# A change to a kernel

A Trainium2 kernel in raw Bass. Each change is traced through the code before it is run; then its result is given, and at the end why.

## The inputs

From the reference program:

~~~python
D_MODEL = 1024
BATCH = 1
SEQ = 512
DEPTH = 1
HEAD_DIM = 64
NSA_HEADS = 8
NSA_KV_HEADS = 2
SWA_HEADS = 8
SWA_KV_HEADS = 2
N_HEADS = NSA_HEADS + SWA_HEADS
MIX_WIDTH = N_HEADS * HEAD_DIM
CMP_LEN = 32
CMP_STRIDE = 16
CMP_HIDDEN = 128
SEL_LEN = 64
N_SEL = 16
NSA_WINDOW = 512
NSA_Q_BLOCK = 64
SWA_WINDOW = 128
SWA_Q_BLOCK = 128
D_FF = 2816
CONV_W = 3
PLE_DIM = 256
RMS_EPS = 1e-6
NEG_INF = -1e30
FORCE_BONUS = 1e6
NSA_Q_W = NSA_HEADS * HEAD_DIM
NSA_KV_W = NSA_KV_HEADS * HEAD_DIM
NSA_GATE_W = 3 * NSA_HEADS
SWA_Q_W = SWA_HEADS * HEAD_DIM
SWA_KV_W = SWA_KV_HEADS * HEAD_DIM
IN_SPLITS = [NSA_Q_W] + [NSA_KV_W] * 6 + [NSA_GATE_W, SWA_Q_W, SWA_KV_W, SWA_KV_W]
IN_WIDTH = sum(IN_SPLITS)
IN_SPLIT_POINTS = [int(v) for v in np.cumsum(IN_SPLITS)[:-1]]
GRID_W = 64
NA_HEADS = 8
NA_HEAD_DIM = 64
NA_WIDTH = NA_HEADS * NA_HEAD_DIM
NA_ROWS = 8
NA_COLS = 16
RET_HEADS = 4
RET_QK_DIM = 64
RET_V_DIM = 2 * RET_QK_DIM
RET_QK_WIDTH = RET_HEADS * RET_QK_DIM
def setup_inputs(seed=0):
    out = dict(first_inputs(seed))
    for name, value in second_inputs(seed + 1).items():
        if name != "x":
            out[name + "_2"] = value
    return out
def setup_inputs(seed=0):
    import zlib
    import numpy as np
    out = dict(_drawn_inputs(seed))
    spreads = {}
    factors = {'cmp_pe_k': 8.0,
     'cmp_pe_v': 4.998,
     'attn_post_g': 3.182,
     'mlp_pre_g': 3.063,
     'conv_b': 8.0,
     'mlp_post_g': 4.633,
     'na_rpb_2': 200.0,
     'ret_norm_gain_2': 22.544,
     'norm_mix_2': 5.492,
     'norm_mlp_2': 14.252,
     'norm_final_2': 19.153}
    for name, (base, spread) in spreads.items():
        noise = np.random.default_rng([zlib.crc32(name.encode()), seed]).standard_normal(out[name].shape)
        drawn = base * np.exp(spread * noise) if base else spread * noise
        out[name] = __import__('jax').numpy.asarray(drawn.astype(out[name].dtype))
    for name, factor in factors.items():
        out[name] = (out[name] * factor).astype(out[name].dtype)
    return out
~~~

## The kernel

This version passes the check below. Parts that the changes do not touch are left out, as marked.

~~~python
from contextlib import ExitStack
import numpy as np
import concourse.bass as bass
from concourse import mybir
F32 = mybir.dt.float32
F32R = mybir.dt.float32r
ALU = mybir.AluOpType
ACT = mybir.ActivationFunctionType
AX = mybir.AxisListType
P = 128
T = 512
EPS = 1e-6
# ... lines 13 to 29 left out
    def add(name, n, cols, at=0):
# ... lines 31 to 75 left out
WHERE = {(name, k): i for i, (name, k, _) in enumerate(PIECES)}
# ... lines 77 to 81 left out
    def up(self, *keys, by=1):
        self.n += by
        for k in keys:
            self.value[k] = self.n
        return self.h, by
    def at(self, key):
        return self, self.value.get(key, 0) if Sig.counting else self.value[key]
# ... lines 89 to 92 left out
    def wait_ge(self, *marks):
        for sig, v in marks:
            if self.seen.get(sig, 0) < v:
                self.seen[sig] = v
                self.op.wait_ge(sig.h, v)
class Count:
    def then_inc(self, handle, by):
        return self
    def wait_ge(self, handle, v):
        return self
    def matmul(self, *a, **k):
        return self
    def transpose(self, *a, **k):
        return self
    def activation(self, *a, **k):
        return self
    def tensor_tensor(self, *a, **k):
        return self
# ... lines 111 to 126 left out
class Banks:
    def __init__(self, aps):
        self.aps, self.free, self.had, self.of, self.out = aps, list(range(8)), {}, {}, {}
    def again(self):
        self.free, self.had = list(range(8)), {}
    def take(self, key):
        b = self.free.pop(0)
        before = self.had.get(b)
        self.had[b], self.of[key] = key, b
        return self.aps[b], [s.at(k) for s, k in self.out.get(before, ())]
    def give(self, key):
        self.free.append(self.of[key])
    def ap(self, key):
        return self.aps[self.of.get(key, 0)]
    def read(self, key, *by):
        self.out[key] = by
# ... lines 143 to 165 left out
class Ring:
    def __init__(self, aps, keys):
        self.aps, self.place, self.out = aps, {k: i for i, k in enumerate(keys)}, {}
        self.keys = list(keys)
    def ap(self, key):
        return self.aps[self.place[key] % len(self.aps)]
    def read(self, key, *by):
        self.out[key] = by
    def before(self, key):
        i = self.place[key] - len(self.aps)
        return [s.at(k) for s, k in self.out.get(self.keys[i], ())] if i >= 0 else []
def build(nc, ins, out):
    ctx = ExitStack()
    with ctx:
        top = [nc.sbuf_base + (-nc.sbuf_base) % 64]
        def at(name, cols, dt, addr):
            return nc.alloc_sbuf_tensor_at(name, [P, cols], dt, offset=addr)
        def new(name, cols, dt=F32):
# ... lines 184 to 194 left out
        bank = Banks([ctx.enter_context(nc.psum_tensor(f"bank{i}", [P, 512], F32)) for i in range(8)])
        RAW = [new(f"raw{i}", 512) for i in range(NRAW)]
        W = [Pair(new(f"wh{i}", 512, F32R), new(f"wl{i}", 512, F32R)) for i in range(NW)]
        r_bc, r2_bc = new("r_bc", T), new("r2_bc", T)
# ... lines 199 to 201 left out
        ones = new("ones", P)
# ... lines 203 to 209 left out
        AH, AL = at("AH", 4096, F32R, aA), at("AL", 4096, F32R, aA + 16384)
        BH, BL = at("BH", 4096, F32R, aB), at("BL", 4096, F32R, aB + 16384)
        A = [Pair(AH[:, T * i:T * (i + 1)], AL[:, T * i:T * (i + 1)]) for i in range(8)]
        B = [Pair(BH[:, T * i:T * (i + 1)], BL[:, T * i:T * (i + 1)]) for i in range(8)]
# ... lines 214 to 239 left out
        X = new("X", 4096)
# ... lines 241 to 248 left out
        SILU = [at(f"silu{i}", T, F32, a_v2 + 2048 * i) for i in range(2)]
# ... lines 250 to 273 left out
        used = [0]
        def cols(n):
            a = used[0]
            used[0] += n
# ... lines 278 to 284 stand in the diff
        lg = cols(8)
        nsink = cols(8)
        M4 = [cols(4) for _ in range(6)]
        S4 = [cols(4) for _ in range(6)]
        g24 = cols(24)
# ... lines 290 to 297 left out
        g_pre, g_post, g_mpre, g_mpost, g2mix, g2mlp, g2fin = (cc(8) for _ in range(7))
# ... lines 299 to 304 left out
        def chunk(t, c):
            return t[:, T * c:T * (c + 1)]
# ... lines 307 to 324 left out
        tmp = Ring(a_tmp, tk)
# ... lines 326 to 329 left out
        s_mm = sem("s_mm")
# ... lines 331 to 333 left out
        s_st = sem("s_st")
# ... lines 335 to 341 left out
        s_fn = sem("s_fn")
        s_cp = sem("s_cp")
# ... lines 344 to 349 left out
        s_sv = sem("s_sv")
        s_rs = sem("s_rs")
        s_ad = sem("s_ad")
        s_dv = sem("s_dv")
        s_wlg = sem("s_wlg")
        s_xlg = sem("s_xlg")
        s_adg = sem("s_adg")
        s_gp = sem("s_gp")
# ... lines 358 to 369 left out
        s_out = sem("s_out")
# ... lines 371 to 414 left out
        def tensor(e):
# ... lines 416 to 424 left out
            def group(name, k, bs, keys, src, ready, ks, first, last):
                G = len(keys)
# ... lines 427 to 442 left out
            def product(name, k0, src, ready, ks, G, kpp, keys, mids=None, fresh=None):
                bs = [bank.take(key) for key in keys]
                n = len(ks)
                for s in range(0, n, kpp):
                    if mids is not None and s in mids:
                        mids[s]()
                    if fresh is not None and s == 0:
                        w, i = weights(name, k0)
                        x = src[ks[0]]
                        e.wait_ge(s_xh.at((fresh, ks[0])))
                        for g in range(G):
                            b, free = bs[g]
                            e.wait_ge(*free)
                            t.matmul(b[:, :], w.h[:, g * P:g * P + P], x.h, start=True, stop=False)
                        for g in range(G):
                            t.matmul(bs[g][0][:, :], w.l[:, g * P:g * P + P], x.h, start=False, stop=False)
                        e.wait_ge(ready(ks[0]))
                        for g in range(G):
                            m = t.matmul(bs[g][0][:, :], w.h[:, g * P:g * P + P], x.l, start=False, stop=False)
                        m.then_inc(*s_mm.up(("p", i)))
                    else:
                        group(name, k0 + s // kpp, bs, keys, src, ready, ks[s:s + kpp], s == 0, s + kpp == n)
# ... lines 465 to 498 left out
            def sums(key, src, *ready):
                b, free = bank.take(("st", key))
                e.wait_ge(*free, *ready)
                t.matmul(b[:, :], ones[:, :], src, start=True, stop=True).then_inc(*s_st.up(key))
                bank.give(("st", key))
# ... lines 504 to 688 left out
            def embedded(m):
                keys = [("e", 2 * m), ("e", 2 * m + 1)]
# ... lines 691 to 706 left out
            def x1(k):
                return s_xl.at(("x1", k))
            c0, g0 = 0, 0
            for gi, n in enumerate(FF1):
                for c in range(c0, c0 + n, 2):
                    keys = [("a", c), ("u", c), ("a", c + 1), ("u", c + 1)]
# ... lines 713 to 719 left out
                    elif c == 2:
                        keys = held + keys
# ... lines 722 to 738 left out
                for i in range(2):
                    keys = [("dn", gi, 4 * i + g) for g in range(4)]
# ... lines 741 to 750 left out
            for m in (0, 2):
# ... lines 752 to 764 left out
                for k in range(4):
                    for j in range(2):
# ... lines 767 to 770 left out
                        for h in range(2):
                            w, i = weights("w_pg", 4 * (m + h) + k)
                            for g in range(2):
# ... lines 774 to 781 left out
                                if done:
                                    d.then_inc(*s_mm.up(*done))
# ... lines 784 to 816 left out
            def variance(p):
# ... lines 818 to 823 left out
                m.then_inc(*s_st.up(("hv", p)))
                bank.give(("hv", p))
            def spread(h):
                b, free = bank.take(("hb", h))
                e.wait_ge(*free, s_rs.at(("hd", h)))
                t.matmul(b[:, :], ones[:, :], tmp.ap(("hd", h))[:, 0:T], start=True, stop=True).then_inc(*s_st.up(("hb", h)))
                bank.give(("hb", h))
            def x3s(k):
                return [x3(k)]
            def half_of(name, i, key):
                part(name, i, B, x3s, [4 * (i % 2) + k for k in range(4)], key, i % 2 == 0, i % 2 == 1)
                if i % 2:
                    bank.give(key)
            half_of("w_ret", 0, ("kq", 0))
            half_of("w_ret", 1, ("kq", 0))
# ... lines 839 to 846 stand in the diff
            s_part(0, 2)
            half_of("w_mid", 2, ("gate", 1))
            v_part(0, 1)
            s_part(0, 3)
            half_of("w_mid", 3, ("gate", 1))
            v_part(0, 2)
            half_of("w_naq", 0, ("naq", 0))
            v_part(0, 3)
            s_part(1, 0)
            half_of("w_naq", 1, ("naq", 0))
# ... lines 857 to 899 left out
            for s in range(10):
# ... lines 901 to 911 left out
                if s >= 2:
                    u = s - 2
                    c = slice(P * (u // 2), P * (u // 2) + P)
# ... lines 915 to 918 left out
                    turn(NA, ("na", s - 1), PP2[(s - 1) % 2])
                for name, i in FILL2.get(s, ()):
                    later.extend(na_part(name, i))
            for key in later:
# ... lines 923 to 940 stand in the diff
                    return s_xlg.at(("up", 8 * gi + k))
                for i in range(2):
                    keys = [("xd", gi, 4 * i + g) for g in range(4)]
                    if gi == 3 and i:
                        for g in range(4):
                            product("w_dn2", 56 + 2 * g, A, up_ready, range(8), 1, 4, [keys[g]])
                            bank.give(keys[g])
                        continue
                    product("w_dn2", 16 * gi + 8 * i, A, up_ready, range(8), 4, 1, keys)
                    for key in keys:
# ... lines 951 to 956 stand in the diff
            def hi(upto):
                while made[0] <= min(upto, N_PIECES - 1):
                    i = made[0]
                    made[0] += 1
                    n = PIECES[i][2]
                    e.wait_ge(s_raw[i % NRAW].at(i))
                    if i >= NW:
                        e.wait_ge(s_mm.at(("p", i - NW)))
                    a.activation(W[i % NW].h[:, 0:n], RAW[i % NRAW][:, 0:n], ACT.Copy).then_inc(*s_wh.up(i))
            def ahead(name, k, n):
                for i in range(n - 1):
                    hi(WHERE[name, k + i] + 4)
            def behind(name, k):
                hi(WHERE[name, k] + 4)
            def square(key, c, src, *ready):
                if c == 0:
                    e.wait_ge(*ready)
                    dst = {"n0": r_bc, "y1": r2_bc, "x1": r2_bc, "y2": r2_bc, "x3": r_bc, "x4": r_bc, "x5": r2_bc}[key]
                    if key == "x1":
                        e.wait_ge(s_st.at("y1"))
                    a.activation(dst[:, :], src, ACT.Square).then_inc(*s_sq.up((key, 0)))
                else:
                    e.wait_ge(*ready, *sqr.before((key, c)))
                    a.activation(sqr.ap((key, c))[:, 0:T], src, ACT.Square).then_inc(*s_sq.up((key, c)))
                    if key in ("y1", "y2", "x5") and c == 7:
                        sqr.read((key, c), (s_st, (key, "c", c)))
            def root(key):
                kr = (*key, "r") if key[0] == "hn" else (key[0], "r")
                r0, b = tmp.ap(kr), bank.ap(("st", key if key[0] == "hn" else key[0]))
                k = key if key[0] == "hn" else key[0]
                e.wait_ge(s_st.at(k), *tmp.before(kr), s_z.at("ones"))
# ... lines 988 to 996 stand in the diff
                e.wait_ge(s_st.at(("bk", key)))
                a.activation(dst[:, :], bank.ap(("bk", key))[:, :], ACT.Copy).then_inc(*s_cp.up(("r2", key)))
                if key == "x1":
                    bank.read(("bk", key), (s_cp, ("r2", key)))
            def e_out(c):
                e.wait_ge(s_mm.at(("o", ("e", c))))
                a.activation(EMB[c][:, :], bank.ap(("e", c))[:, :], ACT.Copy).then_inc(*s_cp.up(("e", c)))
                bank.read(("e", c), (s_cp, ("e", c)))
            def split(key, c, dst, src, scale, *ready):
                e.wait_ge(*ready)
                if scale is None:
                    a.activation(dst.h, src, ACT.Copy).then_inc(*s_xh.up((key, c)))
                else:
                    a.activation(dst.h, src, ACT.Copy, scale=scale).then_inc(*s_xh.up((key, c)))
            def doubled(key, g, t, n, dst, *ready):
                e.wait_ge(*ready)
                o = half(1 - g)
                a.activation(dst.h[half(g), 0:n], t[half(g), 0:n], ACT.Copy).then_inc(*s_qh.up((*key, g)))
                a.activation(dst.h[o, 0:n], t[half(g), 0:n], ACT.Copy).then_inc(*s_qh.up((*key, g, 2)))
            def stacked(key, g, t, dst, *ready):
                e.wait_ge(*ready)
                a.activation(dst[half(g), :], t[half(g), 0:T], ACT.Copy).then_inc(*s_qh.up((*key, g)))
            e.wait_ge(s_z.at("ones"))
# ... lines 1020 to 1028 left out
            def value(b):
                e.wait_ge(s_rs.at(("col", "n0")), s_mm.at(("o", ("w_vtok1", b))))
                a.activation(V1[b].h[:, :], bank.ap(("w_vtok1", b))[:, 0:384], ACT.Copy, scale=rcol[:, b:b + 1]).then_inc(*s_xh.up(("v1", b)))
            def gates_of(b):
                o = bank.ap(("w_vtok1", b))
                e.wait_ge(s_xl.at(("v1", b)))
                a.activation(gates[:, 24 * b:24 * b + 24], o[:, 384:408], ACT.Sigmoid, scale=rcol[:, b:b + 1]).then_inc(*s_fn.up(("gates", b)))
# ... lines 1036 to 1049 left out
            def pack(kv):
                t = tmp.ap(("pack", kv))
                e.wait_ge(s_sv.at(("pack", kv)))
# ... lines 1053 to 1057 left out
                m.then_inc(*s_cp.up(("pack", kv)))
# ... lines 1059 to 1104 left out
            def out_half(key, src, dst, g, ready):
                e.wait_ge(ready)
                a.activation(dst.h[half(g), :], src[half(g), :], ACT.Copy).then_inc(*s_xh.up(key))
            def filled(name, i):
                key, n = fill_info(name, i)
                if name == "w_o_swa":
                    e.wait_ge(s_mm.at(("o", key)))
                    if i >= 3:
                        e.wait_ge(piece("w_nsa", 15))
                    a.activation(ACC1[i][:, :], bank.ap(key)[:, :], ACT.Copy).then_inc(*s_cp.up(key))
# ... lines 1115 to 1120 left out
            for s in range(35):
# ... lines 1122 to 1139 left out
                if s == 8:
                    e.wait_ge(s_cm.at("vc"), s_z.at("zero"))
                    a.activation(VC.h[0:31, :], bank.ap(("vc",))[0:31, 0:128], ACT.Copy).then_inc(*s_qh.up("vc"))
                for name, i in later:
                    behind(name, i)
                if 1 <= s <= 32:
                    u = s - 1
                    kind, j, g = unit(u)
                    if kind == "cmp":
                        e.wait_ge(s_tr.at((u, 0)), *([s_pv.at(u - 3)] if u > 8 else [s_ad.at(("n0", 7))]))
                        a.activation(pct.h[:, :], bank.ap(("tr", u, 0))[:, :], ACT.Copy).then_inc(*s_th.up((u, 0)))
# ... lines 1151 to 1164 left out
            def out1(c):
                square("y1", c, chunk(ACC, c), s_sv.at(("y1", c)))
            for c in range(8):
                hi(WHERE["w_o_nsa", c] + 4)
# ... lines 1169 to 1174 stand in the diff
            e_out(1)
            hi(WHERE["w_ple", 0] + 4)
            for c in range(8):
                split("x1", c, A[c], chunk(X, c), g_mpre[:, c:c + 1], s_sv.at(("x1", c)))
                hi(WHERE["w_ple", 1] + 4 + c)
                if c in (2, 3):
                    e_out(c)
                square("x1", c, chunk(X, c))
            def conv_mid(k):
                e.wait_ge(s_sv.at(("a", k)), *tmp.before(("y", k)))
                a.activation(tmp.ap(("y", k))[:, 0:T], big.ap(k)[:, 2:T + 2], ACT.Identity, bias=conv[:, 4 * k + 3:4 * k + 4],
                             scale=conv[:, 4 * k + 2:4 * k + 3]).then_inc(*s_fn.up(("conv", k)))
            def gelu(k):
                y = tmp.ap(("y", k))
                e.wait_ge(s_dv.at(("conv", k)))
                a.activation(y[:, 0:T], y[:, 0:T], ACT.Gelu_apprx_tanh).then_inc(*s_fn.up(("gelu", k)))
                tmp.read(("y", k), (s_dv, ("ff", k)))
            def ff_high(k, c0, free):
                e.wait_ge(s_dv.at(("ff", k)), free)
                a.activation(B[k - c0].h, tmp.ap(("u", k))[:, 0:T], ACT.Copy).then_inc(*s_xh.up(("ff", k)))
# ... lines 1195 to 1219 left out
            def down_out(gi, c):
                if gi == 0:
                    key = ("dn", 0, c)
                    e.wait_ge(s_mm.at(("o", key)), s_dv.at(("x1", 7)))
                    a.activation(chunk(ACC, c), bank.ap(key)[:, :], ACT.Copy).then_inc(*s_cp.up(key))
# ... lines 1225 to 1227 left out
            def log_decays():
                a.activation(lg, zdec, ACT.Exp).then_inc(*s_fn.up("lg0"))
                e.wait_ge(s_fn.at("lg0"))
                a.activation(lg, lg, ACT.Ln, bias=ones[:, 0:1], scale=-1.0).then_inc(*s_fn.up("lg"))
            def decay_exp(h):
                e.wait_ge(s_dv.at(("decay", h)))
                a.activation(GD[h][:, :], GD[h][:, :], ACT.Exp).then_inc(*s_fn.up(("decay", h)))
            c0, g0 = 0, 0
            for gi, n in enumerate(FF1):
# ... lines 1237 to 1261 left out
                for i in range(2):
                    for j in range(n):
                        hi(WHERE["w_dn1", 16 * gi + n * i + j] + 4)
# ... lines 1265 to 1267 left out
                            down_out(gi, j)
                        if gi == 0 and i == 1:
                            if j == 3:
                                log_decays()
# ... lines 1272 to 1277 stand in the diff
            for c in range(8):
                split("x2", c, A[c], chunk(ACC, c), None, s_dv.at(("x2", c)), s_mm.at(("p", WHERE["w_gu", 87])))
                if c == 2:
                    e_out(7)
                if c == 0:
# ... lines 1283 to 1299 stand in the diff
            def value(b):
                e.wait_ge(s_rs.at(("col", "x3")), s_dv.at(("vc", b)), piece("w_pg", 15))
                a.activation(A[b].h, tmp.ap(("vc", b))[:, 0:T], ACT.Copy, scale=rcol[:, b:b + 1]).then_inc(*s_xh.up(("vr", b)))
            def swap(r):
                b, s = bank.ap(("kq", r)), tmp.ap(("sw", r))
                e.wait_ge(s_mm.at(("o", ("kq", r))), *tmp.before(("sw", r)))
                for i in range(4):
                    o = i ^ 1
                    m = a.activation(s[32 * i:32 * i + 32, 0:T], b[32 * o:32 * o + 32, :], ACT.Copy)
                m.then_inc(*s_cp.up(("sw", r)))
            def rotated(r):
                k, x = ("rq", RQ) if r % 2 else ("rk", RK)
                e.wait_ge(s_dv.at(("rot", r)))
                a.activation(x[r // 2].h[:, :], tmp.ap(("rot", r))[:, 0:T], ACT.Copy).then_inc(*s_qh.up((k, r // 2)))
            def s_part(p, jb):
                for h in (2 * p, 2 * p + 1):
                    sd = SD.ap((h, jb))
                    e.wait_ge(s_sv.at(("sp", h, jb)), *SD.before((h, jb)))
                    a.activation(sd.h[:, :], SPT.ap((h, jb))[:, :], ACT.Copy).then_inc(*s_th.up(("r", h, jb)))
            def gate(h):
                t, sg = tmp.ap(("gate", h)), SILU[h % 2]
                e.wait_ge(s_sv.at(("gate", h)))
                if h >= 2:
                    e.wait_ge(s_dv.at(("gy", h - 2)))
                a.activation(sg[:, :], t[:, 0:T], ACT.Silu).then_inc(*s_fn.up(("silu", h)))
                tmp.read(("gate", h), (s_fn, ("silu", h)))
            def squares(p):
                for h in (2 * p, 2 * p + 1):
                    e.wait_ge(s_pv.at(("r", h, 3)), *sqr.before(("hn", h)))
                    a.activation(sqr.ap(("hn", h))[:, :], bank.ap(("ro", h))[:, :], ACT.Square).then_inc(*s_sq.up(("hn", h)))
                    sqr.read(("hn", h), (s_st, ("hv", p)))
            def roots(p):
                e.wait_ge(s_rs.at(("hv", p)))
                a.activation(hr, hv, ACT.Sqrt).then_inc(*s_fn.up(("hv", p)))
            def ret_split(h):
                e.wait_ge(s_dv.at(("hn", h)), piece("w_pg", 15))
                a.activation(A[4 + h].h, T1[h][:, :], ACT.Copy).then_inc(*s_xh.up(("ret", h)))
            def na_rows(i):
                t, j = tmp.ap(("naq", i)), i // 2
                for g in range(2):
                    n = (2 * j + g) % 4
                    e.wait_ge(s_sv.at(("naq", i)))
# ... lines 1342 to 1345 left out
                    if i % 2:
                        if j < 2:
                            e.wait_ge(s_xlg.at(("ret", 2 * j + 1)), s_xh.at(("ret", 2 * j + 1)))
                        a.activation(NK[n].h[half(g), :], t[half(g), 0:T], ACT.Copy).then_inc(*s_qh.up(("nk", j, g)))
                        a.activation(NK[n].h[half(1 - g), :], t[half(g), 0:T], ACT.Copy).then_inc(*s_qh.up(("nk", j, g, 2)))
                    else:
                        a.activation(NQ[n][half(g), :], t[half(g), 0:T], ACT.Copy).then_inc(*s_qh.up(("nq", j, g)))
# ... lines 1353 to 1417 left out
            for b in range(4):
                o, v = bank.ap(("w_vna", b)), VH2[b]
                e.wait_ge(s_mm.at(("o", ("w_vna", b))), s_tl.at(("r", 3, 3)), s_dv.at(("gy", 3)))
                a.activation(v.h[:, :], o[:, :], ACT.Copy, scale=rcol[:, b:b + 1]).then_inc(*s_xh.up(("vna", b)))
            behind("w_vna", 7)
            def load_bias(h):
                if h >= 2:
                    e.wait_ge(s_sf.at(("bias", h - 2)))
                else:
                    e.wait_ge(s_sv.at(("sp", 3, 3)))
# ... lines 1428 to 1433 left out
            for s in range(10):
# ... lines 1435 to 1438 left out
                for name, i in later:
                    if name == "w_naq" and i % 2:
                        na_rows(i // 2)
                    hi(WHERE[name, i] + 4)
                if s >= 2:
# ... lines 1444 to 1446 left out
                    out_half(key, bank.ap(key), A[u // 2], u % 2, s_pv.at(("na", u)))
                if 1 <= s <= 8:
                    u = s - 1
                    turned(NA, ("na", u), PT2[u % 2], [s_pv.at(("na", u - 2))] if u >= 2 else [s_pv.at(("r", 3, 3))])
# ... lines 1451 to 1468 stand in the diff
                        ahead("w_up", k0, 8)
                    for g in range(4):
                        k, x = 8 * gi + 4 * i + g, A[4 * i + g]
                        r, s = tmp.ap(("rl", k)), tmp.ap(("rs", k))
                        e.wait_ge(s_sv.at(("up", k)), *tmp.before(("rs", k)))
                        a.activation(s[:, 0:T], r[:, 0:T], ACT.Square).then_inc(*s_fn.up(("up", k)))
                        e.wait_ge(s_fn.at(("up", k)), piece("w_out_na", 7) if gi == 0 else piece("w_dn2", 16 * gi - 1))
                        a.activation(x.h, s[:, 0:T], ACT.Copy).then_inc(*s_xh.up(("up", k)))
                        tmp.read(("rl", k), (s_fn, ("up", k)))
                        tmp.read(("rs", k), (s_xlg, ("up", k)))
                    behind("w_up", k0 + 7)
                for i in range(2):
                    k0 = 16 * gi + 8 * i
                    if gi < 3 or i == 0:
                        ahead("w_dn2", k0, 8)
                    if gi == 3:
                        for g in range(4):
# ... lines 1486 to 1496 stand in the diff
            def lo(upto):
                while made[0] <= min(upto, N_PIECES - 1):
                    i = made[0]
                    made[0] += 1
                    if i in ON_POOL:
                        continue
                    n, w = PIECES[i][2], W[i % NW]
                    e.wait_ge(s_wh.at(i))
                    v.tensor_tensor(w.l[:, 0:n], RAW[i % NRAW][:, 0:n], w.h[:, 0:n], ALU.subtract).then_inc(*s_wl.up(i))
            def ahead(name, k, n):
                for i in range(n - 1):
                    lo(WHERE[name, k + i] + 4)
            def behind(name, k):
                lo(WHERE[name, k] + 4)
            def split(key, c, dst, src, scale):
                e.wait_ge(s_xh.at((key, c)))
                if scale is None:
                    v.tensor_tensor(dst.l, src, dst.h, ALU.subtract).then_inc(*s_xl.up((key, c)))
                else:
                    v.scalar_tensor_tensor(out=dst.l, in0=src, scalar=scale, in1=dst.h, op0=ALU.mult,
                                           op1=ALU.subtract).then_inc(*s_xl.up((key, c)))
            def newton(key, kv, kr, scale, dst, *free):
                y, r0, b = tmp.ap(kv), tmp.ap(kr), bank.ap(("st", key))
                e.wait_ge(s_fn.at((key, "ln")), *tmp.before(kv))
                v.tensor_scalar(y[:, 0:T], b[:, :], scale, EPS, ALU.mult, ALU.add).then_inc(*s_rs.up((key, 1)))
                bank.read(("st", key), (s_rs, (key, 1)))
                e.wait_ge(s_fn.at((key, "r0")), s_rs.at((key, 1)))
# ... lines 1524 to 1532 left out
            def columns(key):
                b = bank.ap(("col", key))
                e.wait_ge(s_st.at(("col", key)))
                v.tensor_copy(rcol, b[:, :].rearrange("p (b q) -> p b q", q=P)[:, :, 0]).then_inc(*s_rs.up(("col", key)))
                bank.read(("col", key), (s_rs, ("col", key)))
            def soon(key):
                b = bank.ap(("st", key))[:, 0:256].rearrange("p (b q) -> p b q", q=64)[:, :, 0]
                g, h = rv[:, 4:8], rv[:, 0:4]
                e.wait_ge(s_fn.at((key, "sqrt")))
# ... lines 1542 to 1550 left out
                e.wait_ge(s_rs.at((key, 4)), *tmp.before((key, "d")), s_tab.at("tab"))
# ... lines 1552 to 1555 left out
            def add_square(key, c):
                if c:
                    e.wait_ge(s_sq.at((key, c)), s_sq.at((key, 0)), *([s_ad.at((key, c - 1))] if c > 1 else []))
                    v.tensor_tensor(r2_bc[:, :], r2_bc[:, :], sqr.ap((key, c))[:, 0:T], ALU.add).then_inc(*s_ad.up((key, c)))
                    sqr.read((key, c), (s_ad, (key, c)))
# ... lines 1561 to 1607 left out
            def pack(kv):
                e.wait_ge(s_cp.at(("pack", kv)), s_aux.at("in"))
                x5 = cx[:, :].rearrange("p (g n l two) -> p l g n two", g=2, two=2, l=8)
# ... lines 1611 to 1767 left out
            def y1(c):
                key = ("wo", c)
                e.wait_ge(s_mm.at(("o", key)), s_cp.at(("wos", 7)), s_pv.at(31))
                v.tensor_tensor(chunk(ACC, c), bank.ap(key)[:, :], ACC1[c][:, :], ALU.add).then_inc(*s_sv.up(("y1", c)))
# ... lines 1772 to 1789 left out
                v.tensor_tensor(chunk(X, c), chunk(X, c), tmp.ap(("x1", c))[:, 0:T], ALU.add).then_inc(*s_sv.up(("x1", c)))
# ... lines 1791 to 1920 left out
            def x2_scaled(c):
                t, b = tmp.ap(("x2", c)), bank.ap(("bk", "y2"))
                e.wait_ge(s_st.at(("bk", "y2")), *tmp.before(("x2", c)))
                v.scalar_tensor_tensor(out=t[:, 0:T], in0=chunk(ACC, c), scalar=g_mpost[:, c:c + 1], in1=b[:, :], op0=ALU.mult,
                                       op1=ALU.mult).then_inc(*s_dv.up(("y2", c)))
                bank.read(("bk", "y2"), (s_dv, ("y2", 7)))
            def x2_sum(c):
                e.wait_ge(s_dv.at(("y2", c)))
                v.tensor_tensor(chunk(ACC, c), chunk(X, c), tmp.ap(("x2", c))[:, 0:T], ALU.add).then_inc(*s_dv.up(("x2", c)))
# ... lines 1930 to 1945 left out
            for m in (0, 2):
                for k in range(8):
                    lo(WHERE["w_pg", 4 * m] + k + 4)
                for c in range(2 * m, 2 * m + 4):
                    s, x = tmp.ap(("sg", c)), tmp.ap(("es", c))
                    e.wait_ge(s_fn.at(("sg", c)), s_cp.at(("e", c)), *tmp.before(("es", c)))
                    v.tensor_tensor(x[:, 0:T], EMB[c][:, :], s[:, 0:T], ALU.mult).then_inc(*s_dv.up(("es", c)))
                    tmp.read(("sg", c), (s_dv, ("es", c)))
# ... lines 1954 to 1961 stand in the diff
            v.tensor_tensor(cr[:, :], cr[:, :], r_bc[:, :], ALU.mult)
            v.tensor_tensor(sr[:, :], sr[:, :], r_bc[:, :], ALU.mult).then_inc(*s_dv.up("tables"))
            behind("w_vret", 7)
            def heads(ap):
                return ap.rearrange("p (h d) -> p h d", h=4)
            def centred(b):
                o, m, t = heads(bank.ap(("w_vret", b))[:, :]), mv[b % 2], tmp.ap(("vc", b))
                e.wait_ge(s_mm.at(("o", ("w_vret", b))), *tmp.before(("vc", b)))
                if b >= 2:
                    e.wait_ge(s_dv.at(("vc", b - 2)))
                v.tensor_reduce(m, o, AX.X, ALU.add).then_inc(*s_dv.up(("vm", b)))
# ... lines 1973 to 1982 left out
            def straight(r):
                b, t = bank.ap(("kq", r)), tmp.ap(("rot", r))
                e.wait_ge(s_cp.at(("sw", r)), *tmp.before(("rot", r)), s_dv.at("tables"))
                v.tensor_tensor(t[:, 0:T], b[:, :], cr[:, :], ALU.mult).then_inc(*s_dv.up(("cos", r)))
                bank.read(("kq", r), (s_dv, ("cos", r)))
            def rotated(r):
                t, w = tmp.ap(("rot", r)), tmp.ap(("sw", r))
                e.wait_ge(s_dv.at(("cos", r)), s_gp.at(("sin", r)))
# ... lines 1991 to 1997 left out
            def s_part(p, jb):
                for h in (2 * p, 2 * p + 1):
                    b, t = bank.ap(("sp", h, jb)), SPT.ap((h, jb))
                    e.wait_ge(s_sc.at(("r", h, jb)), s_fn.at(("decay", h)), *SPT.before((h, jb)))
                    v.scalar_tensor_tensor(out=t[:, :], in0=b[:, :], scalar=0.125, in1=GD[h][:, 384 - P * jb:896 - P * jb],
                                           op0=ALU.mult, op1=ALU.mult).then_inc(*s_sv.up(("sp", h, jb)))
# ... lines 2004 to 2011 left out
            def gated(h):
                e.wait_ge(s_pv.at(("r", h, 3)), s_fn.at(("silu", h)), s_sq.at(("hn", h)))
# ... lines 2014 to 2016 left out
            def head_norms(p):
                b = bank.ap(("hv", p))
                e.wait_ge(s_st.at(("hv", p)), *([s_rs.at(("hv", p - 1, 4))] if p else []))
                v.tensor_scalar(hv, b[:, 0:8], 1.0 / 128, EPS, ALU.mult, ALU.add).then_inc(*s_rs.up(("hv", p)))
                bank.read(("hv", p), (s_rs, ("hv", p)))
                e.wait_ge(s_fn.at(("hv", p)))
# ... lines 2023 to 2145 left out
            def x_add(c, key, done, *ready):
                e.wait_ge(s_mm.at(("o", key)), *ready)
                v.tensor_tensor(chunk(X, c), chunk(X, c), bank.ap(key)[:, :], ALU.add).then_inc(*s_sv.up(done))
                bank.read(key, (s_sv, done))
# ... lines 2150 to 2164 left out
            for s in range(10):
# ... lines 2166 to 2173 left out
                for name, i in later:
                    na_filled(name, i)
                    lo(WHERE[name, i] + 4)
                if s >= 2:
                    u = s - 2
                    key = ("ob", "na", u // 2, u % 2)
                    out_half(key, bank.ap(key), A[u // 2], u % 2)
                later = FILL2.get(s, ())
# ... lines 2182 to 2199 stand in the diff
                        ahead("w_up", k0, 8)
                    for g in range(4):
                        k = 8 * gi + 4 * i + g
                        r = tmp.ap(("rl", k))
                        e.wait_ge(s_mm.at(("o", ("up", k))), *tmp.before(("rl", k)), s_rs.at("x4"))
                        v.scalar_tensor_tensor(out=r[:, 0:T], in0=bank.ap(("up", k))[:, :], scalar=0.0, in1=r_bc[:, :], op0=ALU.max,
                                               op1=ALU.mult).then_inc(*s_sv.up(("up", k)))
                        bank.read(("up", k), (s_sv, ("up", k)))
                    behind("w_up", k0 + 7)
                for i in range(2):
                    k0 = 16 * gi + 8 * i
# ... lines 2211 to 2226 stand in the diff
            g = e.op
            made = sorted(ON_POOL)
            def lo(upto):
                while made and made[0] <= upto:
                    i = made.pop(0)
                    n, w = PIECES[i][2], W[i % NW]
                    e.wait_ge(s_wh.at(i))
                    g.tensor_tensor(w.l[:, 0:n], RAW[i % NRAW][:, 0:n], w.h[:, 0:n], ALU.subtract).then_inc(*s_wlg.up(i))
            def add_square(key, c, dst):
                if c:
                    e.wait_ge(s_sq.at((key, c)), s_sq.at((key, 0)), *([s_adg.at((key, c - 1))] if c > 1 else []))
                    g.tensor_tensor(dst[:, :], dst[:, :], sqr.ap((key, c))[:, 0:T], ALU.add).then_inc(*s_adg.up((key, c)))
                    sqr.read((key, c), (s_adg, (key, c)))
            g.memset(ones[:, :], 1.0)
            g.memset(eps, EPS).then_inc(*s_z.up("ones"))
# ... lines 2242 to 2264 left out
            def sine(r):
                w = tmp.ap(("sw", r))
                e.wait_ge(s_cp.at(("sw", r)), s_dv.at("tables"))
                g.tensor_tensor(w[:, 0:T], w[:, 0:T], sr[:, :], ALU.mult).then_inc(*s_gp.up(("sin", r)))
            def ret_low(h):
                e.wait_ge(s_xh.at(("ret", h)))
                g.tensor_tensor(A[4 + h].l, T1[h][:, :], A[4 + h].h, ALU.subtract).then_inc(*s_xlg.up(("ret", h)))
# ... lines 2272 to 2275 left out
            for s in range(10):
                for name, i in FILL2.get(s, ()):
                    lo(WHERE[name, i] + 4)
            for c in range(8):
                add_square("x4", c, r_bc)
            for gi in range(4):
                for k in range(8):
# ... lines 2283 to 2288 stand in the diff
            def load(upto):
                while sent[0] <= min(upto, N_PIECES - 1):
                    i = sent[0]
                    sent[0] += 1
# ... lines 2293 to 2297 left out
            for c in range(8):
                d.dma_start(chunk(xin, c), ins["xT"][:, T * c:T * (c + 1)]).then_inc(*s_x[c].up("in", by=16))
# ... lines 2300 to 2315 left out
            for c in range(4):
                d.dma_start(X[:, 1024 * c:1024 * (c + 1)], ins["xT"][:, 1024 * c:1024 * (c + 1)]).then_inc(*s_x2[c].up("in", by=16))
            d.dma_start(praw[:, :], ins["pT"]).then_inc(*s_p.up("in", by=16))
            d.dma_start(dpn[:, :], ins["dist_r"]).then_inc(*s_t3.up("in", by=16))
            load(WHERE["w_ple", 3] + 2)
            e.wait_ge(s_dv.at(("ff", 21)), s_xl.at(("p", 1)))
# ... lines 2322 to 2331 stand in the diff
        Sig.counting = False
        for sig in sigs:
            sig.n = 0
        bank.again()
# ... lines 2336 to 2353 left out
def packed(w, groups, kpp, G):
    K = w.shape[0] // P
    w4 = w.reshape(K, P, -1, P)
    out = []
    for grp in groups:
        for k0 in range(0, K, kpp):
            out.append(w4[k0:k0 + kpp][:, :, grp, :].transpose(1, 0, 2, 3).reshape(P, kpp * G * P))
    return np.ascontiguousarray(np.stack(out))
# ... lines 2362 to 2364 left out
def constants():
# ... lines 2366 to 2381 left out
    x, r2 = v[None, :] // 8, v[None, :] % 8
# ... lines 2383 to 2397 left out
def na_bias(rpb):
    q = np.arange(P)
    out = []
    for q0, k0, nk in ((0, 0, 32), (16, 0, 48), (48, 32, 32)):
# ... lines 2402 to 2404 left out
        lo = np.clip(qc - 8, 0, 48)
# ... lines 2406 to 2409 left out
def arranged(a):
# ... lines 2411 to 2414 left out
    at = np.cumsum([0, 512] + [128] * 6 + [24, 512, 128, 128])
    qn, kc, vc, ksl, vsl, kwn, vwn, gn, qs, ks, vs = (w[:, at[i]:at[i + 1]] for i in range(11))
    one = [[i] for i in range(8)]
    four = [[0, 1, 2, 3], [4, 5, 6, 7]]
# ... lines 2419 to 2432 left out
    parts, k0 = [], 0
# ... lines 2434 to 2438 left out
    r["w_dn1t"] = packed(wd[P * (k0 + 4):P * (k0 + 6)], one, 2, 1)
    two = [[2 * i, 2 * i + 1] for i in range(4)]
    r["w_ple"] = packed(a["w_ple"][0], two, 2, 2)
    r["w_pg"] = packed(a["w_ple_gate"][0], two, 2, 2)
# ... lines 2443 to 2445 left out
    r["w_vret"] = f(rv.reshape(8, P, 512))
    r["w_vna"] = f(nv.reshape(8, P, 512))
    r["w_ret"] = packed(np.concatenate([rk, rq], axis=1), [[0], [2], [1], [3]], 4, 1)
    r["w_mid"] = packed(rg, one[:4], 4, 1)
# ... lines 2450 to 2456 stand in the diff
                                + [packed(dn[3072:], four[:1], 1, 4), packed(dn[3072:], one[4:], 4, 1)])
    for kv in ("k", "v"):
        w1 = a["cmp_w1_" + kv][0].reshape(16, 2, 64, P).transpose(1, 2, 0, 3).reshape(P, 2048)
        pe = a["cmp_pe_" + kv][0].reshape(16, 2, 64).transpose(1, 2, 0).reshape(P, 16)
# ... lines 2461 to 2487 left out
~~~

## The check

Each version is built for the chip and then run in the instruction-level simulator with its race detector on. The run must end, and the outputs must be finite and agree with the reference within bounds. A version can fail by a data race, a semaphore race, a deadlock, NaN or inf, wrong values, a read of memory that it has not written, or a refusal by the build. The simulator fills memory that was never written with NaN and refuses most reads of bytes that still belong to an earlier tile.

## Change 1, to the kernel above

~~~diff
--- before.py
+++ after.py
@@ -278,7 +278,7 @@
             assert used[0] <= 128
             return small[:, a:a + n]
         eps = cols(1)
-        warm = {k: cols(1) for k in ("y1", "x1", "y2", "x5")}
+        warm = {k: cols(1) for k in ("y1", "y2", "x5")}
         rv = cols(8)
         rv_out = cols(4)
         rcol = cols(4)
@@ -839,8 +839,8 @@
             columns("x3", s_rs.at("x3"))
             for i in range(2, 8):
                 half_of("w_ret", i, ("kq", i // 2))
+            half_of("w_mid", 0, ("gate", 0))
             s_part(0, 0)
-            half_of("w_mid", 0, ("gate", 0))
             s_part(0, 1)
             half_of("w_mid", 1, ("gate", 0))
             v_part(0, 0)
@@ -923,18 +923,16 @@
                 bank.give(key)
             def na_out(k):
                 return s_xl.at(("ob", "na", k, 1))
-            for i in range(2):
-                keys = [("xo", 4 * i + g) for g in range(4)]
-                product("w_out_na", 4 * i, A, na_out, [0, 1, 2, 3], 4, 1, keys)
-                for key in keys:
-                    bank.give(key)
+            for c in range(8):
+                product("w_out_na", c, A, na_out, [0, 1, 2, 3], 1, 4, [("xo", c)])
+                bank.give(("xo", c))
             def x4(k):
                 return s_xl.at(("x4", k))
             for gi in range(4):
                 for i in range(2):
                     keys = [("up", 8 * gi + 4 * i + g) for g in range(4)]
                     product("w_up", 16 * gi + 8 * i, B, x4, range(8), 4, 1, keys,
-                            {7: lambda: sums("x4", r_bc[:, :], s_adg.at(("x4", 7)))} if gi == i == 0 else None)
+                            {3: lambda: sums("x4", r_bc[:, :], s_adg.at(("x4", 7)))} if gi == i == 0 else None)
                     for key in keys:
                         bank.give(key)
                 def up_ready(k, gi=gi):
@@ -951,6 +949,13 @@
                         bank.give(key)
             soon("x5")
             soon_back("x5")
+            b, free = bank.take(("bk2", "x5"))
+            e.wait_ge(*free)
+            for i in range(4):
+                c = slice(P * i, P * i + P)
+                m = t.matmul(b[:, c], ones[:, :], tmp.ap(("x5", "d"))[:, c], start=True, stop=True)
+            m.then_inc(*s_st.up(("bk2", "x5")))
+            bank.give(("bk2", "x5"))
         def scalar(e):
             a = e.op
             made = [0]
@@ -988,9 +993,10 @@
                 a.activation(r0[:, 0:T], b[:, :], ACT.Ln, bias=eps, scale=1.0 / 128 if key[0] == "hn" else 1.0 / 1024).then_inc(*s_fn.up((k, "ln")))
                 e.wait_ge(s_fn.at((k, "ln")))
                 a.activation(r0[:, 0:T], r0[:, 0:T], ACT.Exp, scale=-0.5).then_inc(*s_fn.up((k, "r0")))
+            def root_table(key):
+                a.activation(warm[key], eps, ACT.Sqrt)
             def soon(key):
                 b = bank.ap(("st", key))[:, 0:256].rearrange("p (b q) -> p b q", q=64)[:, :, 0]
-                a.activation(warm[key], eps, ACT.Sqrt)
                 e.wait_ge(s_st.at(key))
                 a.activation(rv[:, 4:8], b, ACT.Sqrt, bias=eps, scale=1.0 / 1024).then_inc(*s_fn.up((key, "sqrt")))
             def spread(key, dst):
@@ -1169,6 +1175,8 @@
                 if c in (4, 5):
                     e.wait_ge(s_p.at("in"))
                     a.activation(Pc[c - 4].h, chunk(praw, c - 4), ACT.Copy).then_inc(*s_xh.up(("p", c - 4)))
+                if c == 7:
+                    root_table("y1")
                 out1(c)
             soon("y1")
             e_out(0)
@@ -1272,6 +1280,7 @@
                             elif j > 3:
                                 decay_exp(j - 4)
                 c0 += n
+            root_table("y2")
             down_out(2, 7)
             soon("y2")
             e_out(6)
@@ -1283,17 +1292,21 @@
                     hi(WHERE["w_ple", 3] + 4)
                 else:
                     hi(WHERE["w_ple", 3] + 4 + c)
+            def gate_of_chunk(c):
+                s = tmp.ap(("sg", c))
+                e.wait_ge(s_mm.at(("o", ("z", c))), *tmp.before(("sg", c)))
+                a.activation(s[:, 0:T], bank.ap(("z", c))[:, :], ACT.Sigmoid).then_inc(*s_fn.up(("sg", c)))
+                bank.read(("z", c), (s_fn, ("sg", c)))
             for m in (0, 2):
                 for k in range(8):
                     hi(WHERE["w_pg", 4 * m] + k + 4)
+                gate_of_chunk(2 * m)
                 for c in range(2 * m, 2 * m + 4):
-                    z, s = bank.ap(("z", c)), tmp.ap(("sg", c))
-                    e.wait_ge(s_mm.at(("o", ("z", c))), *tmp.before(("sg", c)))
-                    a.activation(s[:, 0:T], z[:, :], ACT.Sigmoid).then_inc(*s_fn.up(("sg", c)))
-                    bank.read(("z", c), (s_fn, ("sg", c)))
+                    hi(WHERE["w_pg", 4 * m] + 8 + c - 2 * m + 4)
+                    if c < 2 * m + 3:
+                        gate_of_chunk(c + 1)
                     split("x3", c, B[c], chunk(X, c), g2mix[:, c:c + 1], s_dv.at(("x3", c)), piece("w_dn1t", 7))
                     square("x3", c, chunk(X, c))
-                    hi(WHERE["w_pg", 4 * m] + 8 + c - 2 * m + 4)
             ahead("w_vret", 0, 8)
             root(("x3",))
             behind("w_vret", 7)
@@ -1451,18 +1464,15 @@
                 later = FILL2.get(s, ())
             for name, i in later:
                 hi(WHERE[name, i] + 4)
-            for i in range(2):
-                ahead("w_out_na", 4 * i, 4)
-                for g in range(4):
-                    c = 4 * i + g
-                    split("x4", c, B[c], chunk(X, c), g2mlp[:, c:c + 1], s_sv.at(("xo", c)), s_mm.at(("p", WHERE["w_naq", 15])))
-                    square("x4", c, chunk(X, c))
-                behind("w_out_na", 4 * i + 3)
+            for c in range(8):
+                behind("w_out_na", c)
+                split("x4", c, B[c], chunk(X, c), g2mlp[:, c:c + 1], s_sv.at(("xo", c)), s_mm.at(("p", WHERE["w_naq", 15])))
+                square("x4", c, chunk(X, c))
             for gi in range(4):
                 for i in range(2):
                     k0 = 16 * gi + 8 * i
                     if gi == i == 0:
-                        ahead("w_up", k0, 7)
+                        ahead("w_up", k0, 4)
                         root(("x4",))
                         hi(WHERE["w_up", k0 + 6] + 4)
                     else:
@@ -1486,11 +1496,15 @@
                             if i:
                                 hi(WHERE["w_dn2", k0 + 2 * g + 1] + 4)
                             c = 4 * i + g
+                            if c == 7:
+                                root_table("x5")
                             square("x5", c, chunk(X, c), s_sv.at(("xd", 3, c)))
                             e.wait_ge(s_sq.at(("x5", c)))
                             a.activation(chunk(X, c), chunk(X, c), ACT.Copy, scale=g2fin[:, c:c + 1]).then_inc(*s_cp.up(("xg", c)))
                     behind("w_dn2", k0 + 7)
             soon("x5")
+            e.wait_ge(s_st.at(("bk2", "x5")))
+            a.activation(r_bc[:, :], bank.ap(("bk2", "x5"))[:, :], ACT.Copy).then_inc(*s_cp.up(("r2", "x5")))
         def vector(e):
             v = e.op
             made = [0]
@@ -1954,8 +1968,8 @@
                     e.wait_ge(s_dv.at(("es", c)))
                     v.tensor_tensor(grid(chunk(X, c)), rows(chunk(ACC, c)), rows(x[:, 0:T]), ALU.add).then_inc(*s_dv.up(("x3", c)))
                     tmp.read(("es", c), (s_dv, ("x3", c)))
+                    lo(WHERE["w_pg", 4 * m] + 8 + c - 2 * m + 4)
                     split("x3", c, B[c], chunk(X, c), g2mix[:, c:c + 1])
-                    lo(WHERE["w_pg", 4 * m] + 8 + c - 2 * m + 4)
             ahead("w_vret", 0, 8)
             newton("x3", ("x3", "v"), ("x3", "r"), 1.0 / 1024, r_bc[:, :])
             e.wait_ge(s_rs.at("x3"), s_t2.at("in"))
@@ -2182,18 +2196,15 @@
             for name, i in later:
                 na_filled(name, i)
                 lo(WHERE[name, i] + 4)
-            for i in range(2):
-                ahead("w_out_na", 4 * i, 4)
-                for g in range(4):
-                    c = 4 * i + g
-                    x_add(c, ("xo", c), ("xo", c), s_sv.at(("xr", c)))
-                    split("x4", c, B[c], chunk(X, c), g2mlp[:, c:c + 1])
-                behind("w_out_na", 4 * i + 3)
+            for c in range(8):
+                x_add(c, ("xo", c), ("xo", c), s_sv.at(("xr", c)))
+                behind("w_out_na", c)
+                split("x4", c, B[c], chunk(X, c), g2mlp[:, c:c + 1])
             for gi in range(4):
                 for i in range(2):
                     k0 = 16 * gi + 8 * i
                     if gi == i == 0:
-                        ahead("w_up", k0, 7)
+                        ahead("w_up", k0, 4)
                         newton("x4", ("x4", "v"), ("x4", "r"), 1.0 / 1024, r_bc[:, :])
                         lo(WHERE["w_up", k0 + 6] + 4)
                     else:
@@ -2211,16 +2222,16 @@
                     if gi < 3 or i == 0:
                         ahead("w_dn2", k0, 8)
                     for g in range(4):
-                        if gi == 3 and i:
-                            lo(WHERE["w_dn2", k0 + 2 * g + 1] + 4)
                         c = 4 * i + g
                         x_add(c, ("xd", gi, c), ("xd", gi, c), s_sv.at(("xo", c) if gi == 0 else ("xd", gi - 1, c)), s_sq.at(("x4", c)),
                               s_xl.at(("x4", c)))
-                        if gi == 3 and c:
-                            add_square("x5", c - 1)
+                        if gi == 3 and i:
+                            lo(WHERE["w_dn2", k0 + 2 * g + 1] + 4)
+                        if gi == 3 and c < 7:
+                            add_square("x5", c)
                     behind("w_dn2", k0 + 7)
             soon("x5")
-            for c in range(8):
+            for c in range(6):
                 e.wait_ge(s_st.at(("bk", "x5")), s_cp.at(("xg", c)))
                 v.tensor_tensor(chunk(X, c), chunk(X, c), bank.ap(("bk", "x5"))[:, :], ALU.mult).then_inc(*s_dv.up(("out", c)))
         def gpsimd(e):
@@ -2283,6 +2294,9 @@
                     x = A[k]
                     e.wait_ge(s_xh.at(("up", 8 * gi + k)))
                     g.tensor_tensor(x.l, tmp.ap(("rs", 8 * gi + k))[:, 0:T], x.h, ALU.subtract).then_inc(*s_xlg.up(("up", 8 * gi + k)))
+            for c in (6, 7):
+                e.wait_ge(s_cp.at(("r2", "x5")), s_cp.at(("xg", c)))
+                g.tensor_tensor(chunk(X, c), chunk(X, c), r_bc[:, :], ALU.mult).then_inc(*s_gp.up(("out", c)))
         def sync(e):
             d = e.op
             sent = [0]
@@ -2322,10 +2336,10 @@
             d.dma_start(cr[:, :], ins["cos"]).then_inc(*s_t2.up(by=16))
             d.dma_start(sr[:, :], ins["sin"]).then_inc(*s_t2.up("in", by=16))
             load(N_PIECES - 1)
-            for c in range(8):
-                e.wait_ge(s_dv.at(("out", c)))
+            for c in (0, 1, 6, 2, 3, 7, 4, 5):
+                e.wait_ge(s_gp.at(("out", c)) if c > 5 else s_dv.at(("out", c)))
                 d.dma_start(out[:, T * c:T * (c + 1)], chunk(X, c)).then_inc(*s_out.up(("out", c), by=16))
-            e.wait_ge(s_out.at(("out", 7)))
+            e.wait_ge(s_out.at(("out", 5)))
         Sig.counting = True
         for program in (tensor, scalar, vector, gpsimd, sync):
             program(Eng(Count()))
@@ -2450,7 +2464,7 @@
     r["w_naq"] = packed(np.concatenate([nq, nk], axis=1), [[0], [4], [1], [5], [2], [6], [3], [7]], 4, 1)
     w2o = a["w_out_2"][0]
     r["w_out_ret"] = packed(w2o[512:], one, 4, 1)
-    r["w_out_na"] = packed(w2o[:512], four, 1, 4)
+    r["w_out_na"] = packed(w2o[:512], one, 4, 1)
     up, dn = a["w_up_2"][0], a["w_down_2"][0]
     r["w_up"] = packed(up, [list(range(i, i + 4)) for i in range(0, 32, 4)], 1, 4)
     r["w_dn2"] = np.concatenate([packed(dn[1024 * i:1024 * (i + 1)], four, 1, 4) for i in range(3)]
~~~

### Trace

**1. Hunks in order.**
- `warm` drops `"x1"`, so later columns of `small` shift by one.
- Tensor: `half_of("w_mid", 0, ...)` moves ahead of `s_part(0, 0)`. This touches the bank order.
- Tensor: `w_out_na` becomes eight one-chunk products. The x4 sum moves from mid 7 to mid 3.
- Tensor tail: a new bank `("bk2","x5")` is filled from `tmp ("x5","d")`.
- Scalar: `root_table` is split from `soon`. The sigmoid runs one chunk early, and `hi` moves ahead of the x3 split.
- Scalar: the `w_out_na` loop is per chunk, and `ahead("w_up", k0, 4)` replaces 7. The tail copies bk2 into `r_bc`.
- Vector: the matching `lo` moves, an earlier `add_square`, and outputs for six chunks only.
- Pool: multiplies chunks 6 and 7. Sync: new store order and new last key.
- Host: `w_out_na` is packed with `one, 4, 1`.

**2. `warm` and `root_table`.** Could a call still look up `warm["x1"]`? The new `soon` no longer indexes `warm`, and the printed `root_table` calls use y1, y2 and x5, which all exist. Its input `eps` is covered by `s_z.at("ones")`, and no printed line reads the output. The next operations are Square or Copy. The Trainium skill's ScalarE page says cheap functions such as copy are in every set and that the back end places the loads. One column fewer keeps `used[0] <= 128`.

**3. Swap of `w_mid` 0 and `s_part(0, 0)`.** Can the tensor queue now wait for a weight that scalar makes only after the score result? Conversion runs four pieces ahead: handling `w_ret` 7 converts up to position 7+4, which covers `w_mid` 0 to 3. The scalar and vector lines for this stretch are left out. Even `w_ret` 6 plus 4 reaches `w_mid` 2. As for banks, `take` pops the FIFO and waits for the readers of the previous key, and every such key is older than both moved pieces. Gate 0 holds one bank over `s_part(0, 0)`, as it already did over `s_part(0, 1)`. No cycle shows.

**4. Layout of `w_out_na`.** `packed(w2o[:512], one, 4, 1)` has K=4 and eight groups, each P × 4·1·128 = 512 columns. The old form had 2 groups × 4 pieces, also 8 pieces of 512 columns. The call `product(..., [0,1,2,3], 1, 4, [("xo", c)])` has G=1, kpp=4, n=4, so it makes one trip with first true and last `0+4 == 4`. Piece index c equals output chunk c. The values agree.

**5. Waits in the per-chunk loop.** Let W0 be the position of piece 0.
- Vector, c=0: `x_add(0)` comes before `behind`, so who made the low part of W0? Pool's `lo(WHERE[name, i] + 4)` on the last fill piece reaches W0+3 if the pieces follow consumption order.
- Middle, c=4: `x_add(4)` needs W0+4, made by `lo(W0+4)` at c=0.
- c=7 needs W0+7, made at c=3.
- Scalar at c does `hi(W0+c+4)` before waiting for `("xo", c)`. Its slot wait is p(W0+c+4−NW), which is at most W0+c+3 and already converted on both sides.
- Vector's `lo(W0+c+4)` waits for a high part that scalar issues before its split.

A is overwritten only after `piece("w_out_na", 7)`, still the last reader. B still waits for `w_naq` 15. The chain advances.

**6. x4 sum at mid 3.** Tensor does w_up pieces 0 to 2, then waits for `s_adg.at(("x4", 7))`. Does scalar reach `root` without needing piece 3? `ahead(k0, 4)` runs i=0..2, up to k0+6, so the slot wait is p(k0+6−NW) ≤ p(k0+2), which needs NW≥4. The old code had k0+10−NW ≤ k0+6, the same bound, and it passed. Afterwards `hi` and `lo` of k0+10 supply pieces 7 to 10. The four `up` banks are taken before `st`, as before. The squares for x4 are issued before this point.

**7. Sigmoid one chunk early.** For m=0, old order: gate 0, split 0, square 0, hi(12), gate 1. New order: gate 0, hi(12), gate 1, split 0. The same gates precede hi(12), so no additional z bank is held back. Does vector need split 0 first? At c it waits for `sg` c, writes x3 c, then does `lo(12+c)`, which needs scalar's hi before split c. Only then does it wait for `s_xh`. Scalar's hi(12+c) needs p(12+c−NW), with lows made to 11+c. A tmp slot for `sg` c+1 waits for an older key, whose readers are vector's `x2` or `x3` operations. None printed needs split c, though the ring's key list is left out. At the last trip, `c < 2*m+3` stops the call, so each chunk is read once.

**8. Last down product.** Vector now does `x_add` before `lo`. With k0=56, earlier conversion reaches 55+4=59, and chunk 4 needs 56 and 57. After it, lo(61); chunk 5 needs 58 and 59. Then lo(63); chunk 6 needs 60 and 61, and chunk 7 needs 62 and 63. All are present. Scalar does hi(61) at g=0 before square 4, needing only older slots.

`add_square(c)` waits for square c, which follows `x_add(c)`. c=0 is empty, 1 to 6 are added, and 7 stays out, the same set as before. Each add still waits for its predecessor through `s_ad`.

**9. The new bank bk2.** Who writes `("x5","d")` before the matmuls? Vector's `soon`. Tensor has just run `soon_back("x5")`, whose wait is left out but must precede its own use of d on this queue. Four matmuls write disjoint 128-column slices with start set. The PSUM page says `first_mm` clears bits, not data, so earlier slices survive. Each output fits one bank. `take` waits for registered readers, and every earlier key of the tail is given back. Roughly eight takes back lies an `xd` key, whose reader `x_add` registers. Vector reads bk while scalar reads bk2, and neither bank is back in use, so there is no collision.

**10. Writing `r_bc` and the Pool product.** Is an old reader of `r_bc` still open? The last is vector's `("up", 31)`, and scalar waited for `s_sv.at(("up", k))`. The x4 sum is covered by `s_st`, waited for in `root`. Pool waits for `s_cp ("r2","x5")`, later on scalar's in-order queue than `xg` 6 and 7, so X is scaled by then. Its operands are all SBUF, legal for GpSimd. Vector writes chunks 0 to 5 only, so the ranges are disjoint.

**11. Stores.** Chunks 6 and 7 wait on `s_gp`, the others on `s_dv`. Chunk 5 is issued last, so its mark is 8·16=128. That total is reached only when all eight DMAs are complete, whatever their order. The wait is full.

**12. Weighing.** No followed suspicion ends in a failure. The riskiest new access is Pool's read of `r_bc`, closed by `e.wait_ge(s_cp.at(("r2", "x5")), s_cp.at(("xg", c)))`. The remaining doubt lies in unseen ring lengths and the omitted conversion order around `w_mid`. The forecast is a pass.

Verdict before the run: it passes the check (chance of passing: 88 in 100).

### Result

The version passed the check. It also gave the right result on a Trainium2 chip.

## Why change 1 passed

A near version failed with a data race:

~~~text
PsumBankConflict: PSUM bank conflict (core 0): DVE READ(bank2) and the earlier Activation READ(bank2) both use PSUM bank 2, partitions 0-31, and nothing orders them: the earlier instruction is Activation instruction #1096 and engine DVE is only synchronized with Activation instructions through #1095.
Prior Instruction I-3780 : ACT Activation wait:S[s_st]>=22 out=[dt.float32@r_bc_64_set:[[512, 128], [1, 512]]] in=[dt.float32@bank2_set:[[512, 128], [1, 512]], 0, 1, 0] func=ActivationFunctionType.Copy  update:S[s_cp]++1
[cut]
~~~

From that version to this one (the hunks that bear on the fault; 5 others are left out):

~~~diff
--- before.py
+++ after.py
@@ -950,4 +950,11 @@
             soon("x5")
             soon_back("x5")
+            b, free = bank.take(("bk2", "x5"))
+            e.wait_ge(*free)
+            for i in range(4):
+                c = slice(P * i, P * i + P)
+                m = t.matmul(b[:, c], ones[:, :], tmp.ap(("x5", "d"))[:, c], start=True, stop=True)
+            m.then_inc(*s_st.up(("bk2", "x5")))
+            bank.give(("bk2", "x5"))
         def scalar(e):
             a = e.op
@@ -1491,5 +1504,6 @@
                     behind("w_dn2", k0 + 7)
             soon("x5")
-            spread("x5", r_bc)
+            e.wait_ge(s_st.at(("bk2", "x5")))
+            a.activation(r_bc[:, :], bank.ap(("bk2", "x5"))[:, :], ACT.Copy).then_inc(*s_cp.up(("r2", "x5")))
         def vector(e):
             v = e.op
~~~

The easiest place to break is the scaling of the eight output chunks. Vector reads `bank.ap(("bk", "x5"))` for chunks 0 to 5, while scalar must read the same factor to put it in `r_bc` for Pool, which cannot read PSUM.

The near version did that with `spread("x5", r_bc)`, a Copy out of the very bank vector reads. Its message shows this Copy: output `r_bc`, input `bank2`, `s_st` >= 22. The DVE side is cut off; it is likely the `tensor_tensor` of the output loop. That loop waits for `("bk", "x5")`, a tensor mark, and `("xg", c)`, a scalar mark from before the Copy. The latest scalar mark that vector waits for is `("x5", "sqrt")`, in its `soon`, and in scalar's code that Sqrt stands directly before the Copy. This fits a DVE synchronized only through #1095, while the Copy is #1096.

The deciding rule is on the PSUM page and in the message: two engines may not access one bank and quadrant at once, reads against reads included.

This version adds `bank.take(("bk2", "x5"))`, four more matmuls of `("x5", "d")` and a scalar read of `bk2`. `take` pops the front of the free list and `give` appends. The body of `soon_back` is left out, but `bk2` is another bank either way: a bank not yet given back is not in the free list, and one given back stands behind the other free banks. `e.wait_ge(*free)` orders it behind registered readers of its former key. In the starting kernel vector alone read `bk` for x5 in the printed tail.

The trace in hindsight. Step 9 decided it: "Vector reads bk while scalar reads bk2". It stated that the banks differ without showing it from `take` and `give`.

Step 6 is false at "The old code had k0+10−NW ≤ k0+6, the same bound". Old `ahead("w_up", k0, 7)` ends at i=5, so k0+9; that needs NW≥3. The new call reaches k0+6 with only pieces up to k0+2 issued, so NW≥4. The bound became tighter, and the pass settles that NW suffices.

Step 12 ranked Pool's `r_bc` read riskiest, though the bank shared in the near version was the demonstrated risk. Steps 3, 5, 7 and 9 leaned on left-out lines: conversion order, ring keys and `soon_back`. The pass settles those doubts for this version.

To carry over. When a change adds a second engine as reader of a PSUM result, check that an order separates it from the first reader or that it reads a copy in a different bank; read against read also conflicts.
